# A change to a kernel

A Trainium2 kernel in Tile. Each change is traced through the code before it is run; then its result is given, and at the end why.

## The inputs

From the reference program:

~~~python
D_MODEL = 1024
BATCH = 1
SEQ = 512
DEPTH = 2
DEC_BATCH = 8
DEC_SEQ = 4
PAST_LEN = 1024
PAGE_SIZE = 128
N_HEADS_RET = 4
HD_RET = 128
D_RET = N_HEADS_RET * HD_RET
N_HEADS_ATT = 8
HD_ATT = 64
D_ATT = N_HEADS_ATT * HD_ATT
D_MIX = D_RET + D_ATT
D_IN = 4 * D_RET + 3 * D_ATT
SPLITS = (D_RET, 2 * D_RET, 3 * D_RET, 4 * D_RET, 4 * D_RET + D_ATT, 4 * D_RET + 2 * D_ATT)
DIL_PATTERNS = ((128, 1), (512, 4), (2048, 16))
WIN_MAX = 2048
RET_CHUNK = 128
D_FF = 2816
CONV_W = 3
ROPE_THETA = 10000.0
EPS = 1e-6
kernel_name = "hybrid_retention_dilated_attn_convffn_step"
_drawn_inputs = setup_inputs
def setup_inputs(seed: int = 0) -> dict:
    key = jax.random.key(seed)
    ks = jax.random.split(key, 20)
    f32 = jnp.float32
    nrm = lambda k, shape, scale: scale * jax.random.normal(k, shape, f32)
    w_ctx = min(WIN_MAX, PAST_LEN)
    return {
        "x_prompt": nrm(ks[0], (BATCH, SEQ, D_MODEL), 1.0),
        "x_sample": nrm(ks[1], (DEC_BATCH, DEC_SEQ, D_MODEL), 1.0),
        "cache_win_k": nrm(ks[2], (DEPTH, DEC_BATCH, w_ctx, N_HEADS_ATT, HD_ATT), 1.0),
        "cache_win_v": nrm(ks[3], (DEPTH, DEC_BATCH, w_ctx, N_HEADS_ATT, HD_ATT), 1.0),
        "state_ret": nrm(ks[4], (DEPTH, DEC_BATCH, N_HEADS_RET, HD_RET, HD_RET), 0.5),
        "state_conv": nrm(ks[5], (DEPTH, DEC_BATCH, CONV_W - 1, 2 * D_FF), 0.5),
        "norm1_w": 1.0 + nrm(ks[6], (DEPTH, D_MODEL), 0.02),
        "w_in": nrm(ks[7], (DEPTH, D_MODEL, D_IN), D_MODEL ** -0.5),
        "ret_gn_w": 1.0 + nrm(ks[8], (DEPTH, D_RET), 0.02),
        "w_out": nrm(ks[9], (DEPTH, D_MIX, D_MODEL), D_MIX ** -0.5),
        "norm2_w": 1.0 + nrm(ks[10], (DEPTH, D_MODEL), 0.02),
        "w_up": nrm(ks[11], (DEPTH, D_MODEL, 2 * D_FF), D_MODEL ** -0.5),
        "conv_w": nrm(ks[12], (DEPTH, CONV_W, 2 * D_FF), CONV_W ** -0.5),
        "conv_b": nrm(ks[13], (DEPTH, 2 * D_FF), 0.02),
        "w_down": nrm(ks[14], (DEPTH, D_FF, D_MODEL), D_FF ** -0.5),
        "final_norm_w": 1.0 + nrm(ks[15], (D_MODEL,), 0.02),
    }
def setup_inputs(seed=0):
    import zlib
    import numpy as np
    out = dict(_drawn_inputs(seed))
    spreads = {}
    factors = {'ret_gn_w': 4.656, 'final_norm_w': 8.177, 'conv_b': 4.267}
    for name, (base, spread) in spreads.items():
        noise = np.random.default_rng([zlib.crc32(name.encode()), seed]).standard_normal(out[name].shape)
        drawn = base * np.exp(spread * noise) if base else spread * noise
        out[name] = __import__('jax').numpy.asarray(drawn.astype(out[name].dtype))
    for name, factor in factors.items():
        out[name] = (out[name] * factor).astype(out[name].dtype)
    return out
~~~

## The kernel

This version passes the check below. Parts that the changes do not touch are left out, as marked.

~~~python
from contextlib import ExitStack
import numpy as np
import concourse.bass as bass
import concourse.tile as tile
from concourse import mybir
from concourse._compat import with_exitstack
F32 = mybir.dt.float32
F32R = mybir.dt.float32r
AF = mybir.ActivationFunctionType
OP = mybir.AluOpType
PSUM = bass.MemoryType.PSUM
DEPTH, D, SEQ, NB, T = 2, 1024, 512, 8, 4
PAST = 1024
NT = SEQ + NB * T
HC = NT // 2
PC = SEQ // 2
SC = NB * T // 2
KB = D // 128
ZB = 28
FB = 22
GROUPS = ((0, 5), (5, 10), (10, 14), (14, 18), (18, 22))
# ... lines 22 to 27 stand in the diff
_at = 0
for _n, _w in (("ident", 128), ("pbias", 512), ("sbias", 640), ("nbias", 256), ("dmask", 512), ("qdec", 512),
               ("kdec", 4), ("dmask_s", 128), ("kdec_s", 4), ("qdec_s", 16), ("own", 8)):
    CONST[_n] = (_at, _w)
# ... lines 32 to 34 left out
NPAR = 400
class Stream:
    def __init__(self, share):
        self.t = 0.0
# ... lines 39 to 69 stand in the diff
          consts_d, rope_d, y_o, kv_o, pret_o, sret_o, conv_o):
    nc = tc.nc
    pe, act, dve, pool, sp = nc.tensor, nc.scalar, nc.vector, nc.gpsimd, nc.sync
    cpool = ctx.enter_context(tc.tile_pool(name="consts", bufs=1))
    wpool = ctx.enter_context(tc.tile_pool(name="weights", bufs=1))
    work = ctx.enter_context(tc.tile_pool(name="work", bufs=1))
    psum = ctx.enter_context(tc.tile_pool(name="psum", bufs=1, space=PSUM))
    ctx.enter_context(tc.manual_schedule())
    st = Stream(0.7)
    uid = [0]
    def name(s):
# ... lines 81 to 87 stand in the diff
        return work.tile(shape, F32, name=name(s), tag=s, bufs=bufs)
    main = []
    halves = []
    def add_block(src, nk, rhs, evac, pre=None, hook=None):
        i = len(main)
        parts = [(0, nk)] if nk <= 4 else [(0, (nk + 1) // 2), ((nk + 1) // 2, nk)]
        main.append(dict(src=src, nk=nk, rhs=rhs, evac=evac, pre=pre, hook=hook, first=len(halves), parts=parts))
# ... lines 95 to 112 stand in the diff
    ones = cpool.tile([128, 128], F32, name="ones")
    eps = cpool.tile([128, 1], F32, name="eps")
    cst = cpool.tile([128, NCONST], F32, name="cst")
    C = {n: cst[:, a:a + w] for n, (a, w) in CONST.items()}
    ident = C["ident"]
    def load_consts():
        sp.dma_start(cst, consts_d)
    class Norm:
# ... lines 121 to 124 left out
        def feed(self, n, split_too=True):
            if split_too:
# ... lines 127 to 129 left out
                act.activation(h, x[n], AF.Copy, scale=w)
                dve.scalar_tensor_tensor(l, x[n], w, h.bitcast(F32), op0=OP.mult, op1=OP.subtract)
                self.h.append(h)
                self.l.append(l)
# ... lines 134 to 140 left out
        def finish(self):
            ps = psum.tile([128, 2, 512], F32, name=name("ps"), tag="main", bufs=2)
            for c in range(2):
                pe.matmul(ps[:, c, :HC], lhsT=ones, rhs=self.acc[:, c, :], start=True, stop=True)
            src = ps[:, :, :HC]
# ... lines 146 to 151 stand in the diff
            dve.tensor_mul(t, r, r)
            dve.tensor_mul(t, t, v)
            dve.scalar_tensor_tensor(r, t, 1.5, r, op0=OP.add, op1=OP.mult)
            self.rstd = r
            self.acc = None
    norms = [[Norm(0), Norm(2)], [Norm(1), Norm(3)], [Norm(4)]]
    def rhs_of(norm):
        return lambda k: (norm.h[k], norm.l[k])
    def two(ap, w):
        return ap.rearrange("p (c n) -> p c n", c=2)
    def scaled_out(ps, rstd, dst):
        dve.tensor_mul(two(dst[:, 0:SEQ], PC), ps[:, :, 0:PC], rstd[:, :, 0:PC])
        dve.tensor_mul(two(dst[:, SEQ:NT], SC), ps[:, :, PC:HC], rstd[:, :, PC:HC])
    def rotary_out(ps, cos, sin, half, dst):
        a = blk([128, 2, HC], F32, "ra")
        b = blk([128, 2, HC], F32, "rb")
        dve.tensor_mul(a, ps[:, :, :HC], cos)
        for q in range(0, 128, 2 * half):
            lo, hi = slice(q, q + half), slice(q + half, q + 2 * half)
            dve.tensor_mul(b[lo], ps[hi, :, :HC], sin[hi])
# ... lines 172 to 183 stand in the diff
    class Layer:
        pass
    def rope_tables(L, l, first):
        def load():
            tabs = []
            for j in (first, first + 1):
                t = blk([128, 2, HC], F32, "rope")
                sp.dma_start(t, rope_d[:, j])
                tabs.append(t)
            L.tab[first] = tabs
        return load
    def fold_tables(L, first, norm):
        for t in L.tab[first]:
            pool.tensor_mul(t, t, norm.rstd)
    def att_pair(L, l, hp):
        q, k, v = L.qa[hp], L.ka[hp], L.va[hp]
        ps = sec([128, 4, 128])
        for c in range(4):
            pe.transpose(ps[:, c, :], v[:, c * 128:(c + 1) * 128], ident)
        vt = blk([128, 4, 128], F32, "vt")
        act.activation(vt, ps, AF.Copy)
        yield 0.44, 1.5
        ps = sec([32, 128])
        pe.transpose(ps, v[:, SEQ:NT], ident)
        act.activation(L.vs[:, hp * 128:(hp + 1) * 128], ps, AF.Copy)
        L.va[hp] = None
        yield 0.11, 0.5
        po = None
# ... lines 212 to 231 stand in the diff
                    pe.transpose(ps[:, j, :], pr[s][:, j * 128:(j + 1) * 128], ident)
                pt = blk([128, 4, 128], F32, "pt")
                act.activation(pt[:, :i + 1, :], ps[:, :i + 1, :], AF.Copy)
                pts[s] = pt
                yield (i + 1) * 0.11, (1.5 if s else 0.0)
            if po is None:
                po = sec([128, 512])
            for j in range(i + 1):
                for s in range(2):
                    pe.matmul(po[64 * s:64 * s + 64, i * 128:(i + 1) * 128], lhsT=vt[:, j, 64 * s:64 * s + 64],
                              rhs=pts[s][:, j, :], start=j == 0, stop=j == i)
# ... lines 243 to 249 stand in the diff
        for hp in range(4):
            r = slice(32 * hp, 32 * hp + 32)
            pe.matmul(pa[r, :], lhsT=L.qpad[:, hp, b, :], rhs=kt[hp], start=True, stop=True,
                      tile_position=(0, 32 * hp))
        for hp in range(4):
            r = slice(32 * hp, 32 * hp + 32)
            pe.matmul(pb[r, 0:128], lhsT=L.qpad[:, hp, b, :], rhs=kt[4][:, hp * 128:(hp + 1) * 128],
                      start=True, stop=True, tile_position=(0, 32 * hp))
        for hp in range(4):
# ... lines 259 to 264 stand in the diff
        dve.tensor_tensor_reduce(p[:, 512:640], pb[:, :128], C["sbias"][:, 512:], -0.125, 3e38, OP.add, OP.min,
                                 m[:, 1:2])
        dve.tensor_tensor_reduce(p[:, 640:], pb[:, 128:], C["nbias"][:, b * 32:(b + 1) * 32], -0.125, 3e38, OP.add,
# ... lines 268 to 276 stand in the diff
        t1 = blk([128, 4, 128], F32, "pts")
        act.activation(t1, ps, AF.Copy)
        yield 0.44, 0.0
        ps = sec([128, 2, 128])
        pe.transpose(ps[:, 0, :], p[:, 512:640], ident)
        pe.transpose(ps[:32, 1, :], p[:, 640:672], ident)
# ... lines 283 to 289 stand in the diff
            for hp in range(4):
                r = slice(32 * hp, 32 * hp + 32)
                c = slice(hp * 128, hp * 128 + 128)
                if j < 4:
                    lhsT, rhs = t1[:, j, r], vt[j][:, c]
                elif j == 4:
                    lhsT, rhs = t2[:, 0, r], vt[4][:, c]
                else:
                    lhsT, rhs = t2[:32, 1, r], L.vs[:, c]
# ... lines 299 to 322 stand in the diff
            L.vt[b].append(t)
    def split_cat(L, k):
        h = blk([128, 2, HC], F32R, "ch")
        lo = blk([128, 2, HC], F32R, "cl")
        act.activation(h, L.cat[k], AF.Copy)
        dve.tensor_sub(lo, L.cat[k], h.bitcast(F32))
        L.cath[k] = (h, lo)
        L.cat[k] = None
    def ret_head(L, l, h):
        q, k, v = L.qr[h], L.kr[h], L.vr[h]
        ps = sec([128, 4, 128])
# ... lines 334 to 336 left out
        act.activation(kd, ps, AF.Copy, scale=C["kdec"][:, h:h + 1])
        qd = blk([128, 4, 128], F32, "qd")
        pool.tensor_mul(qd, q[:, :SEQ].rearrange("p (c i) -> p c i", c=4),
                        C["qdec"][:, None, h * 128:(h + 1) * 128].to_broadcast([128, 4, 128]))
        yield 0.44, 0.0
        ps = sec([128, 4, 128])
        for c in range(4):
            pe.transpose(ps[:, c, :], v[:, c * 128:(c + 1) * 128], ident)
        vt = blk([128, 4, 128], F32, "rv")
        act.activation(vt, ps, AF.Copy)
        yield 0.44, 0.0
        ps = sec([128, 4, 128])
# ... lines 349 to 352 left out
        dve.tensor_mul(sm, ps, C["dmask"][:, None, h * 128:(h + 1) * 128].to_broadcast([128, 4, 128]))
        yield 0.86, 0.0
        ps = sec([32, 4, 128])
# ... lines 356 to 358 left out
        act.activation(L.kds[:, h, :], ps[:, 0, :], AF.Copy, scale=C["kdec_s"][:32, h:h + 1])
        act.activation(L.vss[:, h, :], ps[:, 1, :], AF.Copy)
        dve.tensor_mul(L.sts[:, h, :], ps[:, 2, :32], C["dmask_s"][:32, h * 32:(h + 1) * 32])
        for b in range(NB):
            pool.tensor_mul(L.qdp[:, h, b, b * T:(b + 1) * T], q[:, SEQ + b * T:SEQ + (b + 1) * T],
                            C["qdec_s"][:, h * T:(h + 1) * T])
        yield 0.4, 0.5
        ps = sec([128, 4, 128])
        for c in range(4):
            pe.matmul(ps[:, c, :], lhsT=kd[:, c, :], rhs=vt[:, c, :], start=True, stop=True)
        ss = blk([128, 4, 128], F32, "ss")
# ... lines 370 to 376 stand in the diff
            pe.matmul(po[:, c, :], lhsT=sm[:, c, :], rhs=vt[:, c, :], start=True, stop=c == 0)
            if c:
                pe.matmul(po[:, c, :], lhsT=qd[:, c, :], rhs=ss[:, c - 1, :], start=False, stop=True)
        bst = small([128, 4, 6], "bst", 2)
        mv = small([128, 4, 2], "mv", 2)
        for c in range(4):
            dve.bn_stats(bst[:, c, :], po[:, c, :])
# ... lines 384 to 395 stand in the diff
        gw = par[:, P_GN + l * 4 + h:P_GN + l * 4 + h + 1]
        dve.scalar_tensor_tensor(L.cat[h][:, :, 0:PC], ps.rearrange("p (c a) n -> p c (a n)", c=2), gw,
                                 L.sg[h][:, :, 0:PC], op0=OP.mult, op1=OP.mult)
        yield 0.44, 0.0
    def ret_sample(L, l):
        po = sec([128, 128])
        for b in range(NB):
            for h in range(4):
                pe.matmul(po[32 * h:32 * h + 32, :], lhsT=L.qdp[:, h, b, :], rhs=L.s0[h][b // 4][:, b % 4, :],
                          start=b == 0, stop=False, tile_position=(0, 32 * h))
        for h in range(4):
            pe.matmul(po[32 * h:32 * h + 32, :], lhsT=L.sts[:, h, :], rhs=L.vss[:, h, :], start=False, stop=True,
                      tile_position=(0, 32 * h))
        bst = small([128, 6], "bst", 2)
        mv = small([128, 2], "mv", 2)
# ... lines 411 to 420 stand in the diff
            gw = par[:, P_GN + l * 4 + h:P_GN + l * 4 + h + 1]
# ... lines 422 to 440 stand in the diff
        L.tab = {}
        L.qa, L.ka, L.va = [None] * 4, [None] * 4, [None] * 4
        L.qr, L.kr, L.vr, L.sg = [None] * 4, [None] * 4, [None] * 4, [None] * 4
# ... lines 444 to 449 stand in the diff
            pool.memset(L.qpad, 0.0)
# ... lines 451 to 456 stand in the diff
            L.kds = small([32, 4, 128], "kds", 1)
            L.vss = small([32, 4, 128], "vss", 1)
            L.sts = small([32, 4, 32], "sts", 1)
        def va(hp):
            def evac(ps):
                if hp == 0:
# ... lines 463 to 476 stand in the diff
                L.qa[hp] = blk([128, NT], F32, "qa")
                rotary_out(ps, *L.tab[2], 32, L.qa[hp])
                for s in range(2):
                    r = slice(64 * s, 64 * s + 64)
# ... lines 481 to 508 stand in the diff
                L.vr[h] = blk([128, NT], F32, "vr")
                scaled_out(ps, norm.rstd, L.vr[h])
            return evac
        def kr(h):
            def evac(ps):
                L.kr[h] = blk([128, NT], F32, "kr")
                rotary_out(ps, *L.tab[0], 64, L.kr[h])
            return evac
        def qr(h):
            def evac(ps):
# ... lines 519 to 525 stand in the diff
        rhs = rhs_of(norm)
        order = []
        for hp in range(4):
            order += [(24 + hp, va(hp)), (20 + hp, ka(hp)), (16 + hp, qa(hp))]
        for h in range(4):
            order.append((12 + h, g(h)))
        for h in range(4):
            order += [(8 + h, vr(h)), (4 + h, kr(h)), (h, qr(h))]
        for n, (zb, evac) in enumerate(order):
            add_block(w_in[l, zb], KB, rhs, evac, pre=begin if n == 0 else None,
                      hook=norm.finish if n == 0 else None)
        def pre_att():
            norm.h, norm.l = [], []
            st.drain(f"att{l}")
            for k in range(4, 8):
                split_cat(L, k)
            for h in range(4):
                L.s0[h] = []
                for g in range(2):
# ... lines 545 to 566 stand in the diff
        def add_att(n):
            return lambda ps: dve.tensor_add(x[n], x[n], ps[:, :, :HC])
        def add_ret(n):
            def evac(ps):
# ... lines 571 to 577 left out
            add_block(w_out[l, n, :, 0:4, :], 4, lambda k: L.cath[k], add_ret(n), pre=pre_ret if n == 0 else None)
    def ffn(l):
        norm, nxt = norms[l][1], norms[l + 1][0]
        F = Layer()
# ... lines 582 to 629 stand in the diff
                dve.tensor_add(x[n], x[n], ps[:, :, :HC])
                if last:
                    nxt.feed(n, l + 1 < DEPTH)
            return evac
        def add_up(gi):
            for j in range(*GROUPS[gi]):
                add_block(w_up[l, j], KB, rhs, up_g(j), pre=begin if j == 0 else None,
                          hook=norm.finish if j == 0 else None)
                add_block(w_up[l, FB + j], KB, rhs, up_v(j))
        def add_down(gi):
# ... lines 640 to 645 stand in the diff
                add_block(w_down[l, n, :, a:b, :], b - a, lambda k, a=a: F.y[a + k], down(n, last),
                          pre=free if n == 0 and gi else None)
        add_up(0)
        for gi in range(1, len(GROUPS)):
# ... lines 650 to 652 left out
    for l in range(DEPTH):
        mixer(l)
        ffn(l)
    sp.dma_start(par, params_d)
    dve.memset(ones, 1.0)
    dve.memset(eps, EPS)
    sp.dma_start(x[0], xin[:, 0])
    sp.dma_start(x[1], xin[:, 1])
# ... lines 661 to 668 stand in the diff
    for n in range(1, 4):
        norms[0][0].feed(n)
    split_w(1)
    for n in range(4, KB):
# ... lines 673 to 685 stand in the diff
                xh, xl = b["rhs"](k)
                for w, r, first, last in ((wh, xh, k == 0, False), (wh, xl, False, False),
                                          (wl, xh, False, k == nk - 1)):
                    for c in range(2):
                        pe.matmul(ps[:, c, :HC], lhsT=w[:, k - a, :], rhs=r[:, c, :], start=first, stop=last)
# ... lines 691 to 697 stand in the diff
    fin.finish()
    for n in range(KB):
        o = blk([128, 2, HC], F32, "yo")
        w = par[:, P_NORM + 32 + n:P_NORM + 33 + n]
        dve.scalar_tensor_tensor(o, x[n], w, fin.rstd, op0=OP.mult, op1=OP.mult)
        sp.dma_start(y_o[:, n], o)
def _tables():
# ... lines 705 to 707 left out
    def put(n, a):
        o, w = CONST[n]
        out[:a.shape[0], o:o + w] = a.reshape(a.shape[0], w)
# ... lines 711 to 725 left out
    nb = np.zeros((128, NB, NB * T), int)
    for b in range(NB):
        for tt in range(T):
            dd = t[:, 0] - tt
            nb[:, b, b * T + tt] = np.where(dd < 0, 0, 1 + 2 * (dd == 0))
    put("nbias", bias(nb))
    scale = f(128 ** -0.5)
    diff = (j - i).astype(f)
    dm = np.stack([np.where(diff >= 0, np.exp(np.maximum(diff, 0) * lg[h]), 0) * scale for h in range(4)], axis=1)
# ... lines 735 to 737 left out
    put("kdec", (np.exp((f(127) - np.arange(128, dtype=f))[:, None] * lg[None, :]) * scale).astype(f))
    a = np.arange(32)
    same = (a[:, None] // T) == (a[None, :] // T)
    ds = (a[None, :] - a[:, None]).astype(f)
    put("dmask_s", np.stack([np.where(same & (ds >= 0), np.exp(np.maximum(ds, 0) * lg[h]), 0) * scale
                             for h in range(4)], axis=1).astype(f))
    put("kdec_s", (np.exp((f(T - 1) - (a % T).astype(f))[:, None] * lg[None, :]) * scale).astype(f))
    put("qdec_s", np.broadcast_to(np.exp((np.arange(T, dtype=f) + 1)[None, None, :] * lg[None, :, None]),
                                  (128, 4, T)).astype(f))
    put("own", (a[:, None] // T == np.arange(NB)[None, :]).astype(f))
    rope = np.zeros((128, 4, 2, HC), f)
    p = np.arange(NT)
    p = np.where(p < SEQ, p, PAST + (p - SEQ) % T).astype(f)
# ... lines 751 to 758 left out
def _chunk(a):
    p = a[..., :SEQ].reshape(a.shape[:-1] + (2, PC))
    s = a[..., SEQ:].reshape(a.shape[:-1] + (2, SC))
    return np.concatenate([p, s], axis=-1)
def _layout(i):
    g = {k: np.asarray(v) for k, v in i.items()}
    a = {}
    tok = np.concatenate([g["x_prompt"].reshape(SEQ, D), g["x_sample"].reshape(NB * T, D)])
    a["xin"] = _chunk(tok.T.reshape(KB, 128, NT).transpose(1, 0, 2))
    def w(n):
        m = g[n]
        return m.reshape(DEPTH, m.shape[1] // 128, 128, m.shape[2] // 128, 128).transpose(0, 3, 2, 1, 4)
# ... lines 771 to 775 left out
    k = k.reshape(DEPTH, NB, PAST, 4, 128)
    kn = k[:, :, 512:].transpose(0, 1, 3, 4, 2)
    ko = k[:, :, old].transpose(0, 1, 4, 3, 2).reshape(DEPTH, NB, 1, 128, 512)
    a["kc"] = np.concatenate([kn, ko], axis=2)
    v = v.reshape(DEPTH, NB, PAST, 512)
    a["vc"] = np.concatenate([v[:, :, 512:].reshape(DEPTH, NB, 4, 128, 512),
                              v[:, :, old].reshape(DEPTH, NB, 1, 128, 512)], axis=2)
    a["s0"] = g["state_ret"].transpose(0, 2, 3, 1, 4)
    a["sctx"] = g["state_conv"].reshape(DEPTH, NB, 2, 2 * FB, 128).transpose(0, 4, 3, 1, 2)
    cw = np.concatenate([g["conv_w"], g["conv_b"][:, None]], axis=1).reshape(DEPTH, 4, 2 * FB, 128)
    norm = np.concatenate([g["norm1_w"], g["norm2_w"], g["final_norm_w"][None]]).reshape(5, KB, 128)
    gn = g["ret_gn_w"].reshape(DEPTH, 4, 128)
    a["params"] = np.concatenate([cw.transpose(3, 0, 2, 1).reshape(128, -1), norm.transpose(2, 0, 1).reshape(128, -1),
# ... lines 789 to 791 left out
_INS = ["xin", "w_in", "w_out", "w_up", "w_down", "kc", "vc", "s0", "sctx", "params", "consts", "rope"]
_OUTS = {"y_o": (128, KB, 2, HC), "kv_o": (DEPTH, 2, 4, 128, NT), "pret_o": (DEPTH, 4, 128, 128),
         "sret_o": (DEPTH, 4, 128, NB, 128), "conv_o": (DEPTH, 128, 2 * FB, 18)}
def kernel(**inputs):
    import concourse.bacc as bacc
    from concourse.bass_utils import run_bass_kernel_spmd as run
    arrays = _layout(inputs)
    nc = bacc.Bacc("TRN2", target_bir_lowering=False, num_devices=1)
    args = [nc.dram_tensor(n, arrays[n].shape, F32, kind="ExternalInput").ap() for n in _INS]
# ... lines 801 to 804 left out
    y, kv, pret, sret, conv = (np.asarray(r[n]) for n in _OUTS)
    y = np.concatenate([y[..., :PC].reshape(128, KB, SEQ), y[..., PC:].reshape(128, KB, NB * T)], axis=-1)
    y = y.transpose(2, 1, 0).reshape(NT, D)
    kv = kv.transpose(0, 1, 4, 2, 3).reshape(DEPTH, 2, NT, 8, 64)
    kvp, kvs = kv[:, :, :SEQ], kv[:, :, SEQ:].reshape(DEPTH, 2, NB, T, 8, 64)
    conv = conv.transpose(0, 3, 2, 1).reshape(DEPTH, 18, 2 * FB * 128)
    return (y[:SEQ].reshape(1, SEQ, D), y[SEQ:].reshape(NB, T, D), kvp[:, 0][:, None], kvp[:, 1][:, None],
            pret[:, None], conv[:, None, :2], kvs[:, 0], kvs[:, 1], sret.transpose(0, 3, 1, 2, 4),
            conv[:, 2:].reshape(DEPTH, NB, 2, 2 * FB * 128))
~~~

## The check

Each version is built for the chip and then run in the instruction-level simulator with its race detector on. The run must end, and the outputs must be finite and agree with the reference within bounds. A version can fail by a data race, a semaphore race, a deadlock, NaN or inf, wrong values, a read of memory that it has not written, or a refusal by the build. The simulator fills memory that was never written with NaN and refuses most reads of bytes that still belong to an earlier tile. Tile gives a tile its slot at its first write; tiles of one tag take their slots in the order in which the code first writes them, while other ready work may be reordered; a deadlock over slots is found when the kernel is built.

## Change 1, to the kernel above

~~~diff
--- before.py
+++ after.py
@@ -22,6 +22,7 @@
 EPS = 1e-6
 NEG = -1e30
 BLK = 562
+NBLK = 51
 DECAY = [float(np.exp(np.float32(128.0) * np.log1p(-np.exp2(np.float32(-5.0 - h))))) for h in range(4)]
 DECAY_S = [float(np.exp(np.float32(4.0) * np.log1p(-np.exp2(np.float32(-5.0 - h))))) for h in range(4)]
 CONST = {}
@@ -39,31 +40,33 @@
         self.credit = 0.0
         self.share = share
         self.gens = []
-    def spawn(self, gen, delay, name):
-        self.gens.append([self.t + delay, gen, name])
+    def spawn(self, gen, delay, name, free=False):
+        self.gens.append([self.t + delay, gen, name, free])
     def _run(self, g):
         try:
-            cost, lat = next(g[1])
+            step = next(g[1])
         except StopIteration:
             self.gens.remove(g)
-            return 0.0
+            return
+        cost, lat = step[:2]
         self.t += cost
+        self.credit -= cost
         g[0] = self.t + lat
-        return cost
+        g[3] = len(step) > 2
+    def _one(self, gated):
+        ready = [g for g in self.gens if g[0] <= self.t and (g[3] or not gated or self.credit > 0)]
+        free = [g for g in ready if g[3]]
+        if ready:
+            self._run((free or ready)[0])
+        return bool(ready)
     def main(self, cost):
         self.t += cost
-        self.credit = min(self.credit + self.share * cost, 6.0)
-        while self.credit > 0:
-            ready = [g for g in self.gens if g[0] <= self.t]
-            if not ready:
-                break
-            self.credit -= self._run(ready[0])
+        self.credit = min(self.credit + self.share * cost, 4.0)
+        while self._one(True):
+            pass
     def drain(self, name):
         while any(g[2].startswith(name) for g in self.gens):
-            ready = [g for g in self.gens if g[0] <= self.t]
-            if ready:
-                self._run(ready[0])
-            else:
+            if not self._one(False):
                 self.t = min(g[0] for g in self.gens)
 @with_exitstack
 def trunk(ctx: ExitStack, tc: tile.TileContext, xin, w_in, w_out, w_up, w_down, kc, vc, s0, sctx_d, params_d,
@@ -81,7 +84,15 @@
         uid[0] += 1
         return f"{s}_{uid[0]}"
     def blk(shape, dt=F32, s="b"):
-        return work.tile(shape, dt, name=name(s), tag="blk", bufs=48)
+        return work.tile(shape, dt, name=name(s), tag="blk", bufs=NBLK)
+    def later(delay, nm, f):
+        def gen():
+            f()
+            return
+            yield
+        st.spawn(gen(), delay, nm, True)
+    def store(dst, src, delay=2.0):
+        later(delay, "store", lambda: sp.dma_start(dst, src))
     def sec(shape):
         return psum.tile(shape, F32, name=name("sec"), tag="sec", bufs=4)
     def small(shape, s, bufs):
@@ -95,18 +106,19 @@
         for a, b in parts:
             halves.append((i, a, b))
     raw, split = {}, {}
-    def load_w(i):
-        if i < len(main):
-            nk = main[i]["nk"]
-            raw[i] = wpool.tile([128, nk, 128], F32, name=name("raw"), tag="raw", bufs=4)
-            sp.dma_start(raw[i], main[i]["src"])
+    def load_w(s):
+        if s < len(halves):
+            i, a, b = halves[s]
+            raw[s] = wpool.tile([128, b - a, 128], F32, name=name("raw"), tag="raw", bufs=6)
+            sp.dma_start(raw[s], main[i]["src"][:, a:b, :])
     def split_w(s):
         if s < len(halves):
             i, a, b = halves[s]
             hi = wpool.tile([128, b - a, 128], F32R, name=name("wh"), tag="wh", bufs=5)
             lo = wpool.tile([128, b - a, 128], F32R, name=name("wl"), tag="wl", bufs=5)
-            act.activation(hi, raw[i][:, a:b, :], AF.Copy)
-            dve.tensor_sub(lo, raw[i][:, a:b, :], hi.bitcast(F32))
+            w = raw.pop(s)
+            act.activation(hi, w, AF.Copy)
+            dve.tensor_sub(lo, w, hi.bitcast(F32))
             split[s] = (hi, lo)
     x = [cpool.tile([128, 2, HC], F32, name=f"x{n}") for n in range(KB)]
     par = cpool.tile([128, NPAR], F32, name="par")
@@ -146,6 +158,7 @@
             r = blk([128, 2, HC], F32, "rstd")
             v = blk([128, 2, HC], F32, "var")
             t = blk([128, 2, HC], F32, "tmp")
+            act.preload_act_table_set("natural_log_exp_and_others")
             act.activation(r, src, AF.Ln, bias=eps, scale=1.0 / D)
             dve.tensor_scalar(v, src, -0.5 / D, -0.5 * EPS, op0=OP.mult, op1=OP.add)
             act.activation(r, r, AF.Exp, scale=-0.5)
@@ -172,12 +185,13 @@
             dve.tensor_mul(b[hi], ps[lo, :, :HC], sin[lo])
         pool.tensor_add(two(dst[:, 0:SEQ], PC), a[:, :, 0:PC], b[:, :, 0:PC])
         pool.tensor_add(two(dst[:, SEQ:NT], SC), a[:, :, PC:HC], b[:, :, PC:HC])
-    def rsqrt_small(out, var, n, tag):
-        v = small([128, n], tag + "v", 2)
-        t = small([128, n], tag + "t", 2)
+    def rsqrt_small(out, var, n):
+        v = small([128, n], "rsv", 2)
+        t = small([128, n], "rst", 2)
         act.activation(out, var, AF.Ln, bias=eps)
+        act.activation(out, out, AF.Exp, scale=-0.5)
         dve.tensor_scalar(v, var, -0.5, -0.5 * EPS, op0=OP.mult, op1=OP.add)
-        act.activation(out, out, AF.Exp, scale=-0.5)
+        yield 0.0, 0.8, True
         dve.tensor_mul(t, out, out)
         dve.tensor_mul(t, t, v)
         dve.scalar_tensor_tensor(out, t, 1.5, out, op0=OP.add, op1=OP.mult)
@@ -212,20 +226,25 @@
         pts = {}
         for i in range(4):
             n = (i + 1) * 128
-            pr = []
+            pr, ms = [], []
             for s in range(2):
                 r = slice(64 * s, 64 * s + 64)
                 ps = sec([128, 512])
                 pe.matmul(ps[:, :n], lhsT=q[r, i * 128:(i + 1) * 128], rhs=k[r, 0:n], start=True, stop=True)
                 p = blk([128, 512], F32, "p")
-                m = small([128, 4], "pm", 4)
+                m = small([128, 4], "pm", 6)
                 dve.tensor_tensor_reduce(p[:, :n], ps[:, :n], C["pbias"][:, 512 - n:], -0.125, 3e38, OP.add, OP.min,
                                          m[:, 0:1])
                 act.activation(p[:, :n], p[:, :n], AF.Exp, bias=m[:, 0:1], scale=-1.0, accum_out=m[:, 1:2])
-                dve.reciprocal(m[:, 2:3], m[:, 1:2])
-                pool.tensor_scalar(p[:, :n], p[:, :n], m[:, 2:3], None, op0=OP.mult)
                 pr.append(p)
-                yield n * 4 / 2400 + 0.02, (3.0 if s else 0.0)
+                ms.append(m)
+                if s == 0:
+                    yield n * 4 / 2400 + 0.02, 0.0
+            yield n * 4 / 2400 + 0.02, 1.2 + n / 500, True
+            for s in range(2):
+                dve.reciprocal(ms[s][:, 2:3], ms[s][:, 1:2])
+                dve.tensor_scalar(pr[s][:, :n], pr[s][:, :n], ms[s][:, 2:3], None, op0=OP.mult)
+            yield 0.0, 1.2
             for s in range(2):
                 ps = sec([128, 4, 128])
                 for j in range(i + 1):
@@ -243,7 +262,10 @@
             yield (i + 1) * 0.22, 0.0
         act.activation(L.cat[4 + hp][:, :, 0:PC], two(po, PC), AF.Copy)
         L.qa[hp] = L.ka[hp] = None
-    def att_sample(L, l, b):
+    def att_front(L, l, b):
+        while L.pending > 1:
+            yield 0.0, 0.7, True
+        L.pending += 1
         kt = L.kt.pop(b)
         pa = sec([128, 512])
         pb = sec([128, 160])
@@ -259,6 +281,8 @@
             r = slice(32 * hp, 32 * hp + 32)
             pe.matmul(pb[r, 128:160], lhsT=L.qpad[:, hp, b, :], rhs=L.ks[:, hp, :],
                       start=True, stop=True, tile_position=(0, 32 * hp))
+        if b + 1 < NB:
+            load_k(L, l, b + 1)
         p = small([128, 672], "sp", 2)
         m = small([128, 8], "sm", 3)
         dve.tensor_tensor_reduce(p[:, :512], pa, C["sbias"][:, :512], -0.125, 3e38, OP.add, OP.min, m[:, 0:1])
@@ -268,9 +292,10 @@
                                  OP.min, m[:, 2:3])
         dve.tensor_reduce(m[:, 3:4], m[:, 0:3], axis=mybir.AxisListType.X, op=OP.min)
         act.activation(p, p, AF.Exp, bias=m[:, 3:4], scale=-1.0, accum_out=m[:, 4:5])
+        yield 1.3, 3.2, True
         dve.reciprocal(m[:, 5:6], m[:, 4:5])
         dve.tensor_scalar(p, p, m[:, 5:6], None, op0=OP.mult)
-        yield 1.2, 4.0
+        yield 0.0, 1.0
         ps = sec([128, 4, 128])
         for j in range(4):
             pe.transpose(ps[:, j, :], p[:, j * 128:(j + 1) * 128], ident)
@@ -283,7 +308,9 @@
         t2 = blk([128, 2, 128], F32, "ptn")
         act.activation(t2[:, 0, :], ps[:, 0, :], AF.Copy)
         act.activation(t2[:32, 1, :], ps[:32, 1, :], AF.Copy)
-        yield 0.22, 1.5
+        yield 0.22, 0.0
+        st.spawn(att_back(L, l, b, t1, t2), 1.5, f"att{l}")
+    def att_back(L, l, b, t1, t2):
         vt = L.vt.pop(b)
         po = sec([128, 128])
         for j in range(6):
@@ -299,24 +326,30 @@
                 pe.matmul(po[r, :], lhsT=lhsT, rhs=rhs, start=j == 0, stop=j == 5, tile_position=(0, 32 * hp))
         o = small([128, 128], "so", 2)
         act.activation(o, po, AF.Copy)
-        if b + 2 < NB:
-            load_kv(L, l, b + 2)
+        if b + 1 < NB:
+            load_v(L, l, b + 1)
         yield 1.4, 1.2
         ps = sec([128, 4, 32])
         pe.transpose(ps.rearrange("p a b -> p (a b)"), o, ident)
         for s in range(2):
             act.activation(L.os[64 * s:64 * s + 64, :, b, :], ps[64 * s:64 * s + 64, :, 4 * s:4 * s + 4], AF.Copy)
         yield 0.11, 0.0
+        L.pending -= 1
+        L.done += 1
+        if L.done == NB:
+            att_sample_done(L)
     def att_sample_done(L):
         for hp in range(4):
             dst = L.cat[4 + hp][:, :, PC:HC]
             pool.tensor_copy(dst, L.os[:, hp].rearrange("p (c b) t -> p c (b t)", c=2))
-    def load_kv(L, l, b):
-        L.kt[b], L.vt[b] = [], []
+    def load_k(L, l, b):
+        L.kt[b] = []
         for j in range(5):
             t = blk([128, 512], F32, "kt")
             sp.dma_start(t, kc[l, b, j])
             L.kt[b].append(t)
+    def load_v(L, l, b):
+        L.vt[b] = []
         for j in range(5):
             t = blk([128, 512], F32, "vt")
             sp.dma_start(t, vc[l, b, j])
@@ -370,7 +403,7 @@
         dve.tensor_copy(ss[:, 0, :], ps[:, 0, :])
         for c in range(1, 4):
             dve.scalar_tensor_tensor(ss[:, c, :], ss[:, c - 1, :], DECAY[h], ps[:, c, :], op0=OP.mult, op1=OP.add)
-        pool.dma_start(pret_o[l, h], ss[:, 3, :])
+        store(pret_o[l, h], ss[:, 3, :])
         yield 0.86, 1.8
         po = sec([128, 4, 128])
         for c in range(4):
@@ -384,12 +417,13 @@
         for c in range(4):
             dve.bn_aggr(mv[:, c, :], bst[:, c, :])
         rs = small([128, 4], "rs", 2)
-        rsqrt_small(rs, mv[:, :, 1], 4, "rs4")
+        L.kr[h] = L.qr[h] = L.vr[h] = None
+        yield 1.5, 1.4, True
+        yield from rsqrt_small(rs, mv[:, :, 1], 4)
         on = blk([128, 4, 128], F32, "on")
         for c in range(4):
             dve.tensor_scalar(on[:, c, :], po[:, c, :], mv[:, c, 0:1], rs[:, c:c + 1], op0=OP.subtract, op1=OP.mult)
-        L.kr[h] = L.qr[h] = L.vr[h] = None
-        yield 1.5, 5.0
+        yield 0.0, 1.5
         ps = sec([128, 4, 128])
         for c in range(4):
             pe.transpose(ps[:, c, :], on[:, c, :], ident)
@@ -411,10 +445,11 @@
         dve.bn_stats(bst, po)
         dve.bn_aggr(mv, bst)
         rs = small([128, 1], "rs", 2)
-        rsqrt_small(rs, mv[:, 1:2], 1, "rs4")
+        yield 2.1, 0.8, True
+        yield from rsqrt_small(rs, mv[:, 1:2], 1)
         on = small([128, 128], "so", 2)
         dve.tensor_scalar(on, po, mv[:, 0:1], rs, op0=OP.subtract, op1=OP.mult)
-        yield 2.1, 4.0
+        yield 0.0, 0.5
         ps = sec([128, 128])
         pe.transpose(ps, on, ident)
         for h in range(4):
@@ -422,19 +457,25 @@
             dve.scalar_tensor_tensor(L.cat[h][:, :, PC:HC], two(ps[:, 32 * h:32 * h + 32], SC), gw,
                                      L.sg[h][:, :, PC:HC], op0=OP.mult, op1=OP.mult)
         yield 0.11, 0.5
-    def ret_state(L, l, h):
-        for g in range(2):
-            bd = work.tile([32, 4, 128], F32, name=name("bd"), tag="bd", bufs=2)
-            pool.tensor_mul(bd, L.vss[:, None, h, :].to_broadcast([32, 4, 128]),
-                            C["own"][:32, g * 4:g * 4 + 4, None].to_broadcast([32, 4, 128]))
-            ps = sec([128, 4, 128])
-            pe.matmul(ps.rearrange("p a b -> p (a b)"), lhsT=L.kds[:, h, :], rhs=bd.rearrange("p a b -> p (a b)"),
-                      start=True, stop=True)
-            s = L.s0[h][g]
-            dve.scalar_tensor_tensor(s, s, DECAY_S[h], ps, op0=OP.mult, op1=OP.add)
-            pool.dma_start(sret_o[l, h, :, g * 4:g * 4 + 4, :], s)
-            yield 0.9, 0.0
-        L.s0[h] = None
+    def ret_state(L, l):
+        for h in range(4):
+            bds = []
+            for g in range(2):
+                bd = work.tile([32, 4, 128], F32, name=name("bd"), tag="bd", bufs=3)
+                dve.tensor_mul(bd, L.vss[:, None, h, :].to_broadcast([32, 4, 128]),
+                               C["own"][:32, g * 4:g * 4 + 4, None].to_broadcast([32, 4, 128]))
+                bds.append(bd)
+            yield 0.0, 1.5
+            for g in range(2):
+                ps = sec([128, 4, 128])
+                pe.matmul(ps.rearrange("p a b -> p (a b)"), lhsT=L.kds[:, h, :],
+                          rhs=bds[g].rearrange("p a b -> p (a b)"), start=True, stop=True)
+                s = L.s0[h][g]
+                dve.scalar_tensor_tensor(s, s, DECAY_S[h], ps, op0=OP.mult, op1=OP.add)
+                store(sret_o[l, h, :, g * 4:g * 4 + 4, :], s)
+                yield 0.9, 0.0
+            L.s0[h] = None
+            yield 0.0, 0.0, True
     def mixer(l):
         L = Layer()
         norm = norms[l][0]
@@ -444,6 +485,7 @@
         L.cat = [None] * 8
         L.cath = [None] * 8
         L.kt, L.vt, L.s0 = {}, {}, [None] * 4
+        L.have, L.pending, L.done = set(), 0, 0
         def begin():
             rope_tables(L, l, 2)()
             L.qpad = work.tile([128, 4, NB, 32], F32, name=name("qpad"), tag="qpad", bufs=1)
@@ -451,6 +493,32 @@
             L.ks = small([128, 4, 32], "ks", 1)
             L.vs = small([32, 512], "vs", 1)
             L.os = small([128, 4, NB, T], "os", 1)
+            def wait(what):
+                while what not in L.have:
+                    yield 0.0, 0.7, True
+                yield 0.0, 3.0
+            def pairs(which):
+                for hp in which:
+                    yield from wait(("qa", hp))
+                    yield from att_pair(L, l, hp)
+                L.have.add(("pairs", which))
+            def samples():
+                yield from wait(("pairs", (0, 2)))
+                load_k(L, l, 0)
+                load_v(L, l, 0)
+                yield 0.0, 4.0
+                yield from wait(("pairs", (1, 3)))
+                for b in range(NB):
+                    yield from att_front(L, l, b)
+            def heads():
+                for h in range(4):
+                    yield from wait(("qr", h))
+                    yield from ret_head(L, l, h)
+                yield from ret_sample(L, l)
+            st.spawn(pairs((0, 2)), 0.0, f"att{l}")
+            st.spawn(pairs((1, 3)), 0.0, f"att{l}")
+            st.spawn(samples(), 0.0, f"att{l}")
+            st.spawn(heads(), 0.0, f"ret{l}")
         def start_ret():
             L.qdp = work.tile([128, 4, NB, 32], F32, name=name("qdp"), tag="qpad2", bufs=1)
             pool.memset(L.qdp, 0.0)
@@ -463,14 +531,14 @@
                     fold_tables(L, 2, norm)
                 L.va[hp] = blk([128, NT], F32, "va")
                 scaled_out(ps, norm.rstd, L.va[hp])
-                pool.dma_start(kv_o[l, 1, hp], L.va[hp])
+                store(kv_o[l, 1, hp], L.va[hp])
             return evac
         def ka(hp):
             def evac(ps):
                 L.ka[hp] = blk([128, NT], F32, "ka")
                 rotary_out(ps, *L.tab[2], 32, L.ka[hp])
                 pool.tensor_copy(L.ks[:, hp, :], L.ka[hp][:, SEQ:])
-                pool.dma_start(kv_o[l, 0, hp], L.ka[hp])
+                store(kv_o[l, 0, hp], L.ka[hp])
             return evac
         def qa(hp):
             def evac(ps):
@@ -481,28 +549,28 @@
                     pool.tensor_copy(L.qpad[r, hp, :, 4 * s:4 * s + 4],
                                      L.qa[hp][r, SEQ:].rearrange("p (b t) -> p b t", b=NB))
                 L.cat[4 + hp] = blk([128, 2, HC], F32, "cat")
-                st.spawn(att_pair(L, l, hp), 4.0, f"att{l}")
+                L.have.add(("qa", hp))
                 if hp == 3:
                     L.tab.pop(2)
-                    load_kv(L, l, 0)
-                    load_kv(L, l, 1)
-                    def all_b():
-                        for b in range(NB):
-                            yield from att_sample(L, l, b)
-                        att_sample_done(L)
-                        yield 0.0, 0.0
-                    st.spawn(all_b(), 8.0, f"att{l}")
             return evac
         def g(h):
             def evac(ps):
                 L.sg[h] = blk([128, 2, HC], F32, "sg")
                 dve.tensor_mul(L.sg[h], ps[:, :, :HC], norm.rstd)
-                if h == 3:
-                    for i in range(4):
-                        act.activation(L.sg[i], L.sg[i], AF.Silu)
+                e = blk([128, 2, HC], F32, "eg")
+                act.activation(e, L.sg[h], AF.Exp, scale=-1.0)
+                def gen():
+                    dve.tensor_scalar(e, e, 1.0, None, op0=OP.add)
+                    dve.reciprocal(e, e)
+                    dve.tensor_mul(L.sg[h], L.sg[h], e)
+                    return
+                    yield
+                st.spawn(gen(), 1.0, f"g{l}", True)
+                if h == 0:
                     rope_tables(L, l, 0)()
+                    start_ret()
+                if h == 1:
                     fold_tables(L, 0, norm)
-                    start_ret()
             return evac
         def vr(h):
             def evac(ps):
@@ -519,7 +587,7 @@
                 L.qr[h] = blk([128, NT], F32, "qr")
                 rotary_out(ps, *L.tab[0], 64, L.qr[h])
                 L.cat[h] = blk([128, 2, HC], F32, "catr")
-                st.spawn(ret_head(L, l, h), 4.0, f"ret{l}")
+                L.have.add(("qr", h))
                 if h == 3:
                     L.tab.pop(0)
             return evac
@@ -545,22 +613,16 @@
                     t = blk([128, 4, 128], F32, "s0")
                     sp.dma_start(t, s0[l, h, :, g * 4:g * 4 + 4, :])
                     L.s0[h].append(t)
-            def chain():
-                while any(gg[2].startswith(f"ret{l}") for gg in st.gens):
-                    yield 0.0, 2.0
-                yield from ret_sample(L, l)
-            def chain2():
-                while any(gg[2].startswith(f"ret{l}") or gg[2].startswith(f"rs{l}") for gg in st.gens):
-                    yield 0.0, 2.0
-                for h in range(4):
-                    yield from ret_state(L, l, h)
-            st.spawn(chain(), 0.0, f"rs{l}")
-            st.spawn(chain2(), 0.0, f"rt{l}")
+            def state():
+                while L.have.isdisjoint([("s0", l)]):
+                    yield 0.0, 1.0, True
+                yield from ret_state(L, l)
+            st.spawn(state(), 0.0, f"rt{l}")
         def pre_ret():
             for k in range(4, 8):
                 L.cath[k] = None
             st.drain(f"ret{l}")
-            st.drain(f"rs{l}")
+            L.have.add(("s0", l))
             for k in range(4):
                 split_cat(L, k)
         n2 = norms[l][1]
@@ -582,48 +644,63 @@
         F.y = {}
         rhs = rhs_of(norm)
         def begin():
-            F.ctx = work.tile([128, 2 * FB, NB, 2], F32, name=name("ctx"), tag="ctx", bufs=1)
-            sp.dma_start(F.ctx, sctx_d[l])
-            F.last = work.tile([128, 2 * FB, 18], F32, name=name("last"), tag="last", bufs=1)
-        def conv(ps, blkno):
+            F.ctx, F.last = [], []
+            for s in range(2):
+                t = blk([128, FB, NB, 2], F32, "ctx")
+                sp.dma_start(t, sctx_d[l, :, s * FB:(s + 1) * FB])
+                F.ctx.append(t)
+                F.last.append(blk([128, FB, 18], F32, "last"))
+        def conv(ps, s, j, out):
+            blkno = s * FB + j
             u = blk([128, BLK], F32, "u")
             us = u[:, 514:562].rearrange("p (b j) -> p b j", j=6)
             pool.memset(u[:, 0:2], 0.0)
-            pool.tensor_copy(us[:, :, 0:2], F.ctx[:, blkno])
+            pool.tensor_copy(us[:, :, 0:2], F.ctx[s][:, j])
             dve.tensor_mul(two(u[:, 2:514], PC), ps[:, :, 0:PC], norm.rstd[:, :, 0:PC])
             dve.tensor_mul(u[:, 514:562].rearrange("p (c b j) -> p c b j", c=2, j=6)[:, :, :, 2:6],
                            ps[:, :, PC:HC].rearrange("p c (b t) -> p c b t", t=T),
                            norm.rstd[:, :, PC:HC].rearrange("p c (b t) -> p c b t", t=T))
-            pool.tensor_copy(F.last[:, blkno, 0:2], u[:, 512:514])
-            pool.tensor_copy(F.last[:, blkno, 2:18].rearrange("p (b j) -> p b j", j=2), us[:, :, 4:6])
             w = [par[:, P_CONV + (l * 44 + blkno) * 4 + j:P_CONV + (l * 44 + blkno) * 4 + j + 1] for j in range(4)]
             c = blk([128, BLK - 2], F32, "c")
             act.activation(c, u[:, 2:562], AF.Identity, bias=w[3], scale=w[2])
+            pool.tensor_copy(F.last[s][:, j, 0:2], u[:, 512:514])
+            pool.tensor_copy(F.last[s][:, j, 2:18].rearrange("p (b j) -> p b j", j=2), us[:, :, 4:6])
+            yield 0.0, 2.0, True
             dve.scalar_tensor_tensor(c, u[:, 1:561], w[1], c, op0=OP.mult, op1=OP.add)
             dve.scalar_tensor_tensor(c, u[:, 0:560], w[0], c, op0=OP.mult, op1=OP.add)
-            return c
+            out.append(c)
         def up_g(j):
             def evac(ps):
-                c = conv(ps, j)
-                act.activation(c, c, AF.Silu)
-                F.g = c
+                def gen():
+                    out = []
+                    yield from conv(ps, 0, j, out)
+                    yield 0.0, 1.2, True
+                    act.activation(out[0], out[0], AF.Silu)
+                    F.g = out[0]
+                st.spawn(gen(), 0.1, "ffn", True)
             return evac
         def up_v(j):
             def evac(ps):
-                c = conv(ps, FB + j)
-                g = F.g
-                y = blk([128, 2, HC], F32, "y")
-                pool.tensor_mul(y[:, :, 0:PC], two(g[:, 0:512], PC), two(c[:, 0:512], PC))
-                tail = lambda t: t[:, 512:560].rearrange("p (c b j) -> p c b j", c=2, j=6)[:, :, :, 2:6]
-                pool.tensor_mul(y[:, :, PC:HC].rearrange("p c (b t) -> p c b t", t=T), tail(g), tail(c))
-                h = blk([128, 2, HC], F32R, "yh")
-                lo = blk([128, 2, HC], F32R, "yl")
-                act.activation(h, y, AF.Copy)
-                dve.tensor_sub(lo, y, h.bitcast(F32))
-                F.y[j] = (h, lo)
-                if j == FB - 1:
-                    pool.dma_start(conv_o[l], F.last)
-                    norm.h, norm.l = [], []
+                def gen():
+                    out = []
+                    yield from conv(ps, 1, j, out)
+                    c, g = out[0], F.g
+                    y = blk([128, 2, HC], F32, "y")
+                    pool.tensor_mul(y[:, :, 0:PC], two(g[:, 0:512], PC), two(c[:, 0:512], PC))
+                    tail = lambda t: t[:, 512:560].rearrange("p (c b j) -> p c b j", c=2, j=6)[:, :, :, 2:6]
+                    pool.tensor_mul(y[:, :, PC:HC].rearrange("p c (b t) -> p c b t", t=T), tail(g), tail(c))
+                    yield 0.0, 2.8, True
+                    h = blk([128, 2, HC], F32R, "yh")
+                    act.activation(h, y, AF.Copy)
+                    yield 0.0, 0.8, True
+                    lo = blk([128, 2, HC], F32R, "yl")
+                    dve.tensor_sub(lo, y, h.bitcast(F32))
+                    F.y[j] = (h, lo)
+                    if j == FB - 1:
+                        for s in range(2):
+                            store(conv_o[l, :, s * FB:(s + 1) * FB], F.last[s])
+                        norm.h, norm.l = [], []
+                st.spawn(gen(), 0.1, "ffn", True)
             return evac
         def down(n, last):
             def evac(ps):
@@ -640,6 +717,7 @@
             a, b = GROUPS[gi]
             last = gi == len(GROUPS) - 1
             def free():
+                st.drain("ffn" if last else "none")
                 for j in range(*GROUPS[gi - 1]):
                     F.y.pop(j)
             for n in range(KB):
@@ -661,8 +739,8 @@
     load_w(0)
     for n in range(2, KB):
         sp.dma_start(x[n], xin[:, n])
-    load_w(1)
-    load_w(2)
+    for s in range(1, 6):
+        load_w(s)
     load_consts()
     norms[0][0].feed(0)
     split_w(0)
@@ -673,13 +751,13 @@
         norms[0][0].feed(n)
     split_w(2)
     for i, b in enumerate(main):
-        load_w(i + 3)
         if b["pre"]:
             b["pre"]()
         nk = b["nk"]
         ps = psum.tile([128, 2, 512], F32, name=name("ps"), tag="main", bufs=2)
         for pi, (a, e) in enumerate(b["parts"]):
             s = b["first"] + pi
+            load_w(s + 6)
             split_w(s + 3)
             wh, wl = split.pop(s)
             for k in range(a, e):
@@ -691,7 +769,6 @@
                 if b["hook"] and k == 5:
                     b["hook"]()
                 st.main(0.7)
-        raw.pop(i)
         b["evac"](ps)
     st.drain("")
     fin = norms[DEPTH][0]
~~~

### Trace

1. The hunks, in order.
- `NBLK = 51`: tag `blk` goes from 48 to 51 slots.
- `Stream`: entries gain a free flag, the credit cap drops to 4.0, and `_one` is added.
- `later` and `store`: deferred DMAs on `sp`.
- `load_w`/`split_w`: `raw` is per half, 6 buffers.
- `finish`: a table preload.
- `rsqrt_small`: becomes a generator, tags `rsv`/`rst`.
- `att_pair`: both exponentials precede both normalisations, `pm` has 6 buffers.
- `att_front`/`att_back`, `load_k`/`load_v`: the sample step is split in two.
- `ret_head`, `ret_sample`: yields inside the normalisation.
- `ret_state`: `bd` has 3 buffers, on VectorE.
- `begin`: persistent generators and `L.have`.
- `g`: Silu is built from Exp; `start_ret` is earlier.
- `ctx`/`last`: halved, moved into `blk`.
- FFN evacuation: moved into generators.
- Main loop: `load_w(s + 6)`.

2. Space. `blk` is sized by BLK: 562*4 = 2248 bytes, padded to 2272; three more give +6816. The new `ctx` is 22*16*4 = 1408 and `last` 22*18*4 = 1584, both smaller. The old pair frees 2816 + 3168 = 5984. `raw` was 4*4096 = 16384 and is 6*2048 = 12288, as no half exceeds 4 k-tiles: -4096. `bd` adds 2048, `pm` 64. The net is -1152 bytes. PSUM stays at 2*2 + 4 = 8 banks. This closes.

3. Weights. Before part s=0, halves 0..5 are loaded and 0..2 split. `load_w(6)` needs a seventh buffer, and half 0's was released by `split_w(0)`. At a middle s the unsplit halves are s+3..s+5, plus s+6: four of six. At the end `if s < len(halves)` guards both. `wh`/`wl` still hold at most four of five. `src[:, a:b, :]` matches `[128, b - a, 128]`.

4. Can the stream loop for ever? A waiting generator yields `0.0, 0.7, True`, so g[0] exceeds t and it is not ready again at once. In `drain`, t moves to the least g[0]. `pre_att` drains `att`; every `("qa", hp)` was added by then. `pre_ret` drains `ret`; all `("qr", h)` exist. `rt` waits on `("s0", l)`, which `pre_ret` adds, and that name is not in the drained prefix. `"pairs", (0, 2)` is added under the same tuple that is awaited. `pending` falls in `att_back`, whose prefix is also `att`. Closed.

5. Main PSUM slots: `conv` now reads `ps` in a generator, after the next block's first matmuls. Block i sits in one slot, i+1 in the other, and the generator (delay 0.1, free) runs at the first `st.main(0.7)` of i+1. Block i+2 comes later. At FFN block 0, `finish` takes the second slot at k=5. Does block 1 then need block 0's unread slot? The slots come from a free pool, and `finish` has issued all its reads of its own tile, so block 1 takes that one. Block 2 takes block 0's after the generator. It closes given the free pool.

6. `F.g`: is it overwritten before `up_v(j)` reads it? A block advances main time by 5.6. `up_g(j)` steps at about 0.7, 2.8 and 4.2, then sets `F.g`. `up_v(j)` reads it at about 5.6+0.7+2.1 = 8.4. `up_g(j+1)` sets it at about 11.2+4.2 = 15.4. Side costs only shorten the waits. All these steps are free of credit. Closed.

7. `F.y` before the down matmuls. `(h, lo)` appears about 6 after evacuation. The body of the group loop is left out in part; the last group has `st.drain("ffn" if last else "none")` before its first rhs. For earlier groups `free` pops the previous group, which fits an `add_up(gi)` before `add_down(gi-1)`. `norm.h, norm.l = []` follows the last up matmul. Each `F.last[s]` is fully written by j = 0..21, and its store is spawned after j=21.

8. `sec` slots, four. Held across yields: `po` of two pairs and `po` of one head, three; every other user then takes one. `att_front` takes two (`pa`, `pb`), but `samples` starts it only after both pair chains finish, so at most one head `po` is held: 3 of 4. `ret_state` releases its tile in the step. Closed.

9. Small tags. `pm`: two pairs hold two each, 4 of 6. `sp`: one front at a time. `so`: two backs can hold `o`, and `ret_sample`'s `on` shares the two buffers. Do three meet? `ret_sample` follows head 3, which starts after qr3, about 3.7 plus 13 of stream time into the drain. A sample takes about 6 to 7, and during that drain nothing is gated by credit. Few samples remain, so a triple overlap looks unlikely, though no line excludes it. `kds`/`vss` with one buffer: layer 0's `ret_state` costs 7.2 and has the whole FFN before layer 1 writes them.

10. `att_front`/`att_back` data. `load_k(b+1)` comes after the matmuls reading `kt`. `load_v(b+1)` comes in back b; back b+1 pops it, and back b stands earlier in the list with an earlier time, so its first step precedes. `done == NB` calls `att_sample_done` before the drain ends and before `split_cat`.

11. `blk` in the FFN: h/l 16, rstd 1, ctx and last 4, `F.y` of two groups at most 20, so 41. Near it u, c, y, h, lo add about 5. Below 51.

12. `blk` in the mixer. Around head 0: h/l 16, rstd 1, cat 4, sg 4, tables 2 = 27. kt 5 and vt 5 make 37. t1/t2 of two pending samples make 41. Head 0 at its widest has q, k, v, kd, qd, rv, sm = 7, so 48; vr1 makes 49. The kr1 evacuation adds kr, ra, rb = 52 if head 0 has not passed its sample step. That step drops q, k, v, giving 49 before ss. `catr` takes a slot only at its first write.

13. Is that overlap met? qr0 is evacuated near 106, head 0 starts near 110, kr1 near 118. The first four head steps cost 0.44+0.44+0.86+0.4 = 2.14, while credit over those 8 is 5.6; a sample uses about 3.5. `heads` stands before the backs in the list, so it probably passes the step in time. A brief excess of one slot is also not by itself a cycle: PE can run on with halves already split and release t1/t2. The risk stays, without a proof of a cycle.

14. Values and stores. `e = exp(-x)`, +1, reciprocal, times x equals Silu; the gate has unit scale, so no overflow. Each generator binds its own `e` and `h`. `store` binds `dst` and `src` as arguments; `ss` and `s0` are not written after it. All stores are fp32 to fp32 on SP without a cast, and the last `st.drain("")` issues the rest. The arithmetic of the softmax and `rsqrt_small` is the same. `bd` on VectorE reads two SBUF inputs starting at partition 0: same quadrant, which the Trainium skill's VectorE page asks for. The Trainium skill does not say anything of `preload_act_table_set`; the set named holds both Exp and Ln.

15. Weighing. No race, stale read or wrong value was found. The riskiest new access is the deferred read of `ps` in `conv`, closed by `st.spawn(gen(), 0.1, "ffn", True)` running before the second next block. The remaining risk is a slot deadlock in `blk`, or less likely in `so`. The forecast is a pass, with deadlock as the alternative.

Verdict before the run: it passes the check (chance of passing: 75 in 100).

### Result

The version passed the check.

## Why change 1 passed

A near version deadlocked:

~~~text
DeadlockException: Deadlock detected!
Tile kt_470_2356 (needed by I-2357, InstDMACopy from kernel.py::347) is waiting for a slot of tag 'blk' of pool 'work' (bufs=47); all of that tag's slots are held by cat_119_664, cat_199_1042, cat_269_1388, cat_69_395, kd_454_2309, kr_394_2021, kt_467_2350, kt_468_2352, kt_469_2354, ptn_459_2323, pts_457_2318, qd_455_2311, qr_442_2231, rope_297_1514, rope_298_1516, rstd_47_225, sg_295_1510, sg_325_1631, sg_343_1729, sg_361_1825, vr_373_1918, vt_430_2204, vt_431_2206, vt_432_2208, vt_433_2210, vt_434_2212, vt_462_2340, vt_463_2342, vt_464_2344, vt_465_2346, vt_466_2348, xh_12_116, xh_15_123, xh [cut]
[cut]
~~~

From that version to this one (the hunks that bear on the fault; 11 others are left out):

~~~diff
--- before.py
+++ after.py
@@ -23,5 +23,5 @@
 NEG = -1e30
 BLK = 562
-NBLK = 47
+NBLK = 51
 DECAY = [float(np.exp(np.float32(128.0) * np.log1p(-np.exp2(np.float32(-5.0 - h))))) for h in range(4)]
 DECAY_S = [float(np.exp(np.float32(4.0) * np.log1p(-np.exp2(np.float32(-5.0 - h))))) for h in range(4)]
@@ -281,5 +282,4 @@
             pe.matmul(pb[r, 128:160], lhsT=L.qpad[:, hp, b, :], rhs=L.ks[:, hp, :],
                       start=True, stop=True, tile_position=(0, 32 * hp))
-        load_v(L, l, b)
         if b + 1 < NB:
             load_k(L, l, b + 1)
@@ -327,4 +327,6 @@
         o = small([128, 128], "so", 2)
         act.activation(o, po, AF.Copy)
+        if b + 1 < NB:
+            load_v(L, l, b + 1)
         yield 1.4, 1.2
         ps = sec([128, 4, 32])
@@ -504,4 +506,5 @@
                 yield from wait(("pairs", (0, 2)))
                 load_k(L, l, 0)
+                load_v(L, l, 0)
                 yield 0.0, 4.0
                 yield from wait(("pairs", (1, 3)))
~~~

The tightest place is tag `blk` during retention heads beside the sample steps. The near version stopped at `kt_470_2356`. The printed part of its list names 31 holders before the `xh` entries. Sixteen `xh`/`xl` tiles would make 47, though that tail is cut. Ten of the holders are `vt`: `vt_430` to `vt_434` and `vt_462` to `vt_466`.

That version ran `load_v(L, l, b)` in `att_front`, just before `load_k(L, l, b + 1)`. Sample b's values then sat beside the previous sample's values, which the pending `att_back` had not yet read.

Here `att_back` calls `load_v(L, l, b + 1)` after its own matmuls have read `vt`, so one set of five serves. The same moment with all five `kt` counts 31 - 5 + 2 + 16 = 44, below `NBLK = 51`. The split `ctx` and `last` add four `blk` tiles, but only in the FFN.

The deciding rule comes from the message and the stated slot rule: a first write waits for a slot. If the releasing reads come later in the fixed order, behind work that itself waits for that write, nothing proceeds. The closing edge is likely an engine queue stopped at a later `blk` write; the message does not print it. Whether 47 slots with the moved load would pass is not run.

On a chip. No chip run of this version is shown, and a pass in the simulator leaves that open.

The trace in hindsight. The forecast was right. Steps 10 and 12 hold the key: one `kt` set and one `vt` set. Step 12 reaches 52 against 51, and step 13 leaves that open, so the closure is partial; the pass settles that no slot cycle arises, in `blk` or in the `so` doubt of step 9. Step 13 is false in "qr0 is evacuated near 106": main blocks alone give 19 * 5.6 = 106.4, and `_run` adds each side cost to `self.t`, about 37.5 for the four pair chains. Step 7 rests partly on left-out lines, step 5 on an assumed free pool, and step 13 on a guessed interleaving.

To carry over. When prefetches share a slot tag with other generators in a fixed order, count how many sets are live at the load, and check that it follows the reads that release the previous set.
